# A change to a kernel

A Trainium2 kernel in Tile for eight cores. Each change is traced through the code before it is run; then its result is given, and at the end why.

## The inputs

From the reference program:

~~~python
D_MODEL = 1024
BATCH = 1
SEQ = 512
DEPTH = 1
N_META = 16
NORM_EPS = 1e-6
ATT_HEADS = 8
ATT_QK_DIM = 64
ATT_V_DIM = 2 * ATT_QK_DIM
ATT_QK_WIDTH = ATT_HEADS * 2 * ATT_QK_DIM
ATT_WIDTH = ATT_HEADS * ATT_V_DIM
Q_BLOCK = 128
DN_HEADS = 8
DN_K_DIM = 128
DN_V_DIM = 128
DN_KEY_WIDTH = DN_HEADS * DN_K_DIM
DN_WIDTH = DN_HEADS * DN_V_DIM
DN_CONV = 4
DN_CONV_CH = 2 * DN_KEY_WIDTH + DN_WIDTH
DN_CHUNK = 64
IN_SIZES = (ATT_QK_WIDTH, ATT_QK_WIDTH, ATT_WIDTH, ATT_WIDTH,
            DN_KEY_WIDTH, DN_KEY_WIDTH, DN_WIDTH, DN_WIDTH, DN_HEADS, DN_HEADS,
            D_MODEL, D_MODEL)
IN_DIM = sum(IN_SIZES)
kernel_name = 'hybrid_diffattn_gdn_block'
_drawn_inputs = setup_float32
def setup_float32(seed: int = 0) -> dict:
    key = jax.random.key(0)
    ks = jax.random.split(key, 20)
    nrm = jax.random.normal
    dt = jnp.exp(jax.random.uniform(ks[8], (DEPTH, DN_HEADS)) * (math.log(0.1) - math.log(0.001))
                 + math.log(0.001))
    return {
        'x': nrm(ks[0], (BATCH, SEQ, D_MODEL), jnp.float32),
        'meta_tokens': nrm(ks[1], (N_META, D_MODEL), jnp.float32),
        'norm_w': 1.0 + 0.02 * nrm(ks[2], (DEPTH, D_MODEL), jnp.float32),
        'w_in': nrm(ks[3], (DEPTH, D_MODEL, IN_DIM), jnp.float32) * D_MODEL ** -0.5,
        'lambda_q1': 0.1 * nrm(ks[4], (DEPTH, ATT_QK_DIM), jnp.float32),
        'lambda_k1': 0.1 * nrm(ks[5], (DEPTH, ATT_QK_DIM), jnp.float32),
        'lambda_q2': 0.1 * nrm(ks[6], (DEPTH, ATT_QK_DIM), jnp.float32),
        'lambda_k2': 0.1 * nrm(ks[7], (DEPTH, ATT_QK_DIM), jnp.float32),
        'attn_norm_w': 1.0 + 0.02 * nrm(ks[9], (DEPTH, ATT_V_DIM), jnp.float32),
        'conv_w': nrm(ks[10], (DEPTH, DN_CONV, DN_CONV_CH), jnp.float32) * DN_CONV ** -0.5,
        'a_log': jnp.log(jax.random.uniform(ks[11], (DEPTH, DN_HEADS), jnp.float32, 1.0, 16.0)),
        'dt_bias': dt + jnp.log(-jnp.expm1(-dt)),
        'dn_norm_w': 1.0 + 0.02 * nrm(ks[12], (DEPTH, DN_V_DIM), jnp.float32),
        'w_branch_attn': nrm(ks[13], (DEPTH, ATT_WIDTH, D_MODEL), jnp.float32) * ATT_WIDTH ** -0.5,
        'w_branch_delta': nrm(ks[14], (DEPTH, DN_WIDTH, D_MODEL), jnp.float32) * DN_WIDTH ** -0.5,
        'w_out': nrm(ks[15], (DEPTH, D_MODEL, D_MODEL), jnp.float32) * D_MODEL ** -0.5,
        'final_norm_w': 1.0 + 0.02 * nrm(ks[16], (D_MODEL,), jnp.float32),
    }
def setup_float32(seed=0):
    import zlib
    import numpy as np
    out = dict(_drawn_inputs(seed))
    spreads = {}
    factors = {'norm_w': 3.842,
     'lambda_k1': 7.321,
     'lambda_q2': 7.785,
     'lambda_k2': 2.936,
     'attn_norm_w': 8.0,
     'dn_norm_w': 8.0,
     'final_norm_w': 2.856}
    for name, (base, spread) in spreads.items():
        noise = np.random.default_rng([zlib.crc32(name.encode()), seed]).standard_normal(out[name].shape)
        drawn = base * np.exp(spread * noise) if base else spread * noise
        out[name] = __import__('jax').numpy.asarray(drawn.astype(out[name].dtype))
    for name, factor in factors.items():
        out[name] = (out[name] * factor).astype(out[name].dtype)
    return out
def setup_inputs():
    return {k: jnp.asarray(v).astype(jnp.bfloat16) for k, v in setup_float32(0).items()}
~~~

## The kernel

This version passes the check below. Parts that the changes do not touch are left out, as marked.

~~~python
import numpy as np
import ml_dtypes
from concourse import mybir
import concourse.bass as bass
A = mybir.AluOpType
AF = mybir.ActivationFunctionType
BF = mybir.dt.bfloat16
F32 = mybir.dt.float32
I32 = mybir.dt.int32
X = mybir.AxisListType.X
GROUPS = [list(range(8))]
OFF = dict(aq=0, ak=1024, av=2048, az=3072, dq=4096, dk=5120, dv=6144, dz=7168, ga=8208, gd=9232)
def input_shard_spec():
    return {}
def _consts():
# ... lines 16 to 18 left out
    parts = dict(
        U=(p <= c),
# ... lines 21 to 23 left out
        negm=np.where(c > p, -1e30, 0.0),
# ... lines 25 to 36 left out
    ident = (p == c).astype(ml_dtypes.bfloat16)
    return ident, cb, at
def kernel(tc, ins, outs):
    nc = tc.nc
    V, S, G, T = nc.vector, nc.scalar, nc.gpsimd, nc.tensor
    mm = T.matmul
# ... lines 43 to 45 left out
    cb_d = nc.inline_tensor(cb_np, name="cb_const")
    with (
        tc.sbuf_pool(name="sb", bufs=1) as sb,
        tc.sbuf_pool(name="wk", bufs=2) as wk,
# ... lines 50 to 56 stand in the diff
        def H(shape, dt=F32, name="ph"):
            return ph.tile(shape, dt, name=name, tag="h")
        def J(shape, dt=F32, name="pj"):
            return pa.tile(shape, dt, name=name, tag="a")
        def W(shape, dt, name):
            return sb.tile(shape, dt, name=name)
        def rsqrt(dst, src, n, w, iters=2):
            y, t = wk.tile([128, w], F32, name="nwy", tag=f"nwy{w}"), wk.tile([128, w], F32, name="nwt", tag=f"nwt{w}")
            y, t = y[0:n], t[0:n]
            V.tensor_scalar(out=y.bitcast(I32), in0=src.bitcast(I32), scalar1=-0.5, scalar2=float(0x5F3759DF), op0=A.mult, op1=A.add)
            for it in range(iters):
                V.tensor_tensor(out=t, in0=y, in1=y, op=A.mult)
                V.scalar_tensor_tensor(out=t, in0=t, scalar=-0.5, in1=src, op0=A.mult, op1=A.mult)
                V.scalar_tensor_tensor(out=dst if it == iters - 1 else y, in0=t, scalar=1.5, in1=y, op0=A.add, op1=A.mult)
        xt = W([128, 5, 1024], BF, "xt")
        ident = W([128, 128], BF, "ident")
        sm = W([32, 128], BF, "sm")
        cb = W([128, cb_np.shape[1]], BF, "cb")
        wdd = W([128, 8, 16], BF, "wdd")
        wv = w_in.rearrange("(k p) c -> p k c", p=128)
        sc = W([128, 2, 8], BF, "sc")
        lamv = W([128, 4, 64], BF, "lamv")
        V.memset(sm[:], 0.0)
        S.dma_start(out=ident[:], in_=id_d[:])
# ... lines 81 to 84 left out
        pid_v = nc.vector.partition_id()
# ... lines 86 to 89 left out
        G.dma_start(out=sm[20:21, :], in_=ins["attn_norm_w"][:, :])
        G.dma_start(out=sm[21:22, :], in_=ins["dn_norm_w"][:, :])
        G.dma_start(out=sc[:, 0, :], in_=ins["a_log"][0].partition_broadcast(128))
        G.dma_start(out=sc[:, 1, :], in_=ins["dt_bias"][0].partition_broadcast(128))
        wt = {}
# ... lines 95 to 99 left out
        for i, n in enumerate(("lambda_q1", "lambda_k1", "lambda_q2", "lambda_k2")):
            G.dma_start(out=lamv[:, i, :], in_=ins[n][0].partition_broadcast(128))
        for n in ("dv", "dq", "ak", "aq", "av", "az", "dz", "ga", "gd"):
            wload(n)
        for n, src in (("ba", "w_branch_attn"), ("bd", "w_branch_delta")):
            wt[n] = W([128, 8, 128], BF, "w_" + n)
            nc.sync.dma_start(out=wt[n][:], in_=ins[src][0].rearrange("(k p) c -> p k c", p=128)[:, :, bass.ds(pid * 128, 128)])
        xres = W([128, 2, 256], BF, "xres")
        fnw = W([128, 256], BF, "fnw")
        for q in range(4):
            nc.sync.dma_start(out=xres[32 * q:32 * q + 32, :, :], in_=x[0].rearrange("(h t) c -> t h c", h=2)[bass.ds(pid * 32, 32), :, 256 * q:256 * q + 256])
            nc.sync.dma_start(out=fnw[32 * q:32 * q + 32, :], in_=ins["final_norm_w"][256 * q:256 * q + 256].partition_broadcast(32))
        wo = W([128, 8, 1024], BF, "wo")
# ... lines 113 to 266 stand in the diff
        E = W([128, 4, 128], BF, "E")
        S.activation(out=E[:], in_=p[:], func=AF.Exp)
        V.tensor_tensor(out=E[:], in0=E[:], in1=C["U"].unsqueeze(1).to_broadcast([128, 4, 128]), op=A.mult)
        p = H([128, 32])
# ... lines 271 to 273 left out
        for j, m in enumerate(("U", "L", "ones")):
            hl(p[:, 5 * j:5 * j + 4], C[m], lambda i: gh[:, i, 0:4])
        hl(p[0:16, 9:10], C["L"][0:16, 0:16], lambda i: gh[0:16, i, 4:5])
        hl(p[0:16, 16:32], C["L"][0:16, 0:16], lambda i: Um[:, i, :])
        Em = W([16, 16], BF, "Em")
        S.activation(out=Em[:], in_=p[0:16, 16:32], func=AF.Exp)
        V.tensor_tensor(out=Em[:], in0=Em[:], in1=C["U"][0:16, 0:16], op=A.mult)
        ex = W([128, 3, 5], F32, "ex")
        S.activation(out=ex[:, :, 0:4], in_=p[:, 0:15].rearrange("p (a b) -> p a b", a=3)[:, :, 0:4], func=AF.Exp)
        S.activation(out=ex[0:16, 1, 4:5], in_=p[0:16, 9:10], func=AF.Exp)
        Ec = W([128, 5, 32], BF, "Ec")
        G.memset(Ec[:], 0.0)
        for q in range(4):
            qs = slice(32 * q, 32 * q + 32)
            V.tensor_copy(out=Ec[qs, 0:4, :], in_=E[qs, :, qs])
        V.tensor_copy(out=Ec[0:16, 4, 0:16], in_=Em[:])
        def bc(m):
            return C[m].unsqueeze(1).to_broadcast([128, 5, 32])
        Ec3 = W([128, 3, 5, 32], BF, "Ec3")
        for i, m in enumerate(("m8", "l8", "l16")):
            (V if i == 0 else G).tensor_tensor(out=Ec3[:, i], in0=Ec[:], in1=bc(m), op=A.mult)
        sqk = W([128, 528], BF, "sqk")
        p = P([128, 5])
        for h in range(3):
            hs = slice(256 * h, min(256 * h + 256, 528))
            V.tensor_tensor(out=sqk[:, hs], in0=kT[:, hs], in1=kT[:, hs], op=A.mult)
# ... lines 300 to 307 stand in the diff
        V.reciprocal(out=b[:], in_=ks[:])
        V.tensor_tensor(out=b[:], in0=b[:], in1=beta[:], op=A.mult)
        bE3 = W([128, 3, 5, 32], F32, "bE3")
        V.tensor_tensor(out=bE3[:, 0], in0=Ec3[:, 0], in1=b[:].unsqueeze(2).to_broadcast([128, 5, 32]), op=A.mult)
        pc = P([128, 5, 32])
        for n in range(5):
            for q in range(4):
                o = 128 * n + 32 * q if n < 4 else 512
                mm(pc[32 * q:32 * q + 32, n, :], lhsT=kT[:, o:o + 32], rhs=kT[:, o:o + 32], start=True, stop=True, tile_position=(0, 32 * q))
        def cp(name):
            return W([128, 2, 5, 32], BF, name)
        def tmm(pt, slot, lhs, ls, r, rs, start=True, stop=True):
            for n in range(5):
                for q in range(4):
                    qs = slice(32 * q, 32 * q + 32)
                    mm(pt[qs, slot, n, :], lhsT=lhs[qs, ls, n, :], rhs=r[qs, rs, n, :], start=start, stop=stop, tile_position=(32 * q, 32 * q))
        NM, PP = cp("NM"), cp("PP")
        V.tensor_tensor(out=NM[:, 0], in0=pc[:], in1=bE3[:, 0], op=A.mult)
        V.transpose(out=NM[:, 1].rearrange("p a b -> p (a b)"), in_=NM[:, 0].rearrange("p a b -> p (a b)"))
# ... lines 327 to 329 left out
        V.tensor_tensor(out=PP[:, 0], in0=bc("i32"), in1=NM[:, 0], op=A.subtract)
        V.tensor_tensor(out=PP[:, 1], in0=bc("i32"), in1=NM[:, 1], op=A.subtract)
        N2 = cp("N2")
        V.tensor_copy(out=N2[:, 0], in_=p[:, 0])
        S.copy(out=N2[:, 1], in_=p[:, 1])
# ... lines 335 to 344 left out
        S.copy(out=N4[:], in_=p4[:])
        V.tensor_tensor(out=P2[:], in0=PP[:], in1=pp[:], op=A.add)
        pp = P([128, 2, 5, 32])
        tmm(pp, 0, P2, 1, N4, 0)
        tmm(pp, 1, P2, 0, N4, 1)
        YT = cp("YT8")
        V.tensor_tensor(out=YT[:], in0=P2[:], in1=pp[:], op=A.add)
        for lev, Cu in ((8, C8), (16, C16)):
            pq = P([128, 1, 5, 32])
            tmm(pq, 0, Cu, 0, YT, 1)
            R = W([128, 1, 5, 32], BF, f"R{lev}")
            V.tensor_tensor(out=R[:, 0], in0=bc("i32"), in1=pq[:, 0], op=A.subtract)
# ... lines 357 to 365 stand in the diff
            for j in range(2):
                cs = slice(256 * h + 128 * j, 256 * h + 128 * j + 128)
                mm(p[:, j, :], lhsT=kT[:, cs], rhs=kT[:, cs], start=True, stop=True)
            for j in range(2):
                n = 2 * h + j
                V.scalar_tensor_tensor(out=NA[:, n, 0, :], in0=p[:, j, :], scalar=b[:, n:n + 1], in1=E[:, n, :], op0=A.mult, op1=A.mult)
        vT = conv(2, "dv", H)
        qT = conv(1, "dq", H)
        V.tensor_tensor(out=bk[:, 0:4], in0=b[:, 0:4], in1=ex[:, 1, 0:4], op=A.mult)
        V.tensor_tensor(out=bk[0:16, 4:5], in0=b[0:16, 4:5], in1=ex[0:16, 1, 4:5], op=A.mult)
        rk = W([128, 5], F32, "rk")
        rsqrt(rk[:], ks[:], 128, 5)
        V.scalar_tensor_tensor(out=vr_s[:], in0=rk[:], scalar=0.5, in1=ks[:], op0=A.mult, op1=A.mult)
        p = H([128, 512])
        for i in range(2):
            mm(p[:], lhsT=C["ones"], rhs=Uhl[:, i].rearrange("p a b -> p (a b)"), start=i == 0, stop=i == 1)
        egb = W([128, 512], BF, "egb")
        S.activation(out=egb[:], in_=p[:], func=AF.Exp)
# ... lines 384 to 386 left out
        pk, pv = H([128, 4, 128], BF), H([128, 4, 128], BF)
        for n in range(4):
            T.transpose(pk[:, n, :], kT[:, n * 128:n * 128 + 128], C["ident"])
        for n in range(4):
            T.transpose(pv[:, n, :], vT[:, n * 128:n * 128 + 128], C["ident"])
        def tb(a):
            return a.unsqueeze(2).to_broadcast([128, 4, 128])
# ... lines 394 to 400 stand in the diff
        V.tensor_scalar(out=kd_m[:], in0=pm[:, 0, :], scalar1=bk[0:16, 4:5], scalar2=None, op0=A.mult)
        V.tensor_scalar(out=rhs_m[:], in0=pm[:, 1, :], scalar1=vr_s[0:16, 4:5], scalar2=None, op0=A.mult)
        for h in range(2):
            p = H([128, 2, 128])
            for j in range(2):
                cs = slice(256 * h + 128 * j, 256 * h + 128 * j + 128)
                mm(p[:, j, :], lhsT=kT[:, cs], rhs=qT[:, cs], start=True, stop=True)
            for j in range(2):
                n = 2 * h + j
                V.scalar_tensor_tensor(out=NA[:, n, 1, :], in0=p[:, j, :], scalar=b[:, n:n + 1], in1=E[:, n, :], op0=A.mult, op1=A.mult)
        qe = W([128, 512], BF, "qe")
# ... lines 412 to 425 stand in the diff
                lo, hi = slice(o, o + bsz), slice(o + bsz, o + 2 * bsz)
                for n in range(4):
                    mm(pq[hi, n, :], lhsT=NA[lo, n, 0, hi], rhs=Tl[lo, n, lo], start=True, stop=True, tile_position=(o, o + bsz))
            Qt = W([128, 4, bsz], BF, f"Qt{bsz}")
            for o in pairs:
                hi = slice(o + bsz, o + 2 * bsz)
                if o:
                    S.copy(out=Qt[hi], in_=pq[hi])
                else:
                    V.tensor_copy(out=Qt[hi], in_=pq[hi])
            py, pt = P([128, 4, bsz]), P([128, 4, bsz])
            for o in pairs:
                lo, hi = slice(o, o + bsz), slice(o + bsz, o + 2 * bsz)
                for n in range(4):
                    mm(py[lo, n, :], lhsT=Qt[hi, n, :], rhs=Y[hi, n, hi], start=True, stop=True, tile_position=(o + bsz, o))
                    if bsz == 32 and o == 0:
                        mm(pt[hi, n, :], lhsT=Y[hi, n, hi], rhs=Qt[hi, n, :], start=True, stop=True, tile_position=(o + bsz, o + bsz))
            for o in pairs:
                lo, hi = slice(o, o + bsz), slice(o + bsz, o + 2 * bsz)
                if bsz == 32 and o == 0:
# ... lines 446 to 452 stand in the diff
        p = P([128, 128])
        mm(p[:], lhsT=kd_m[:], rhs=xs_m[:], start=True, stop=True)
        V.tensor_copy(out=St[:, 0, :], in_=p[:])
        xs = W([128, 4, 2, 128], BF, "xs")
        An = W([128, 4, 128], BF, "An")
        Qe = W([128, 512], BF, "Qe")
        for h in range(2):
            p = P([128, 2, 2, 128])
            for j in range(2):
                n = 2 * h + j
                mm(p[:, j, :, :].rearrange("p a b -> p (a b)"), lhsT=Y[:, n, :], rhs=rhs[:, n, :, :], start=True, stop=True)
            S.copy(out=xs[:, 2 * h:2 * h + 2, 1, :], in_=p[:, :, 1, :])
# ... lines 465 to 486 left out
        V.tensor_scalar(out=epq[:], in0=pq[:], scalar1=1.28e-4, scalar2=5.12e-10, op0=A.mult, op1=A.add)
        def head_norm(po, ssn, eps, n0, n1, og, zg, ws, alloc):
            w = n1 - n0
            m2, r = wk.tile([128, w], F32, name="m2", tag=f"m2{w}"), wk.tile([128, w], F32, name="hr", tag=f"hr{w}")
            V.scalar_tensor_tensor(out=m2[:], in0=ssn, scalar=1.0 / 128, in1=eps, op0=A.mult, op1=A.add)
            rsqrt(r[:], m2[:], 128, w)
            on = wk.tile([128, w, 128], BF, name="on", tag=f"on{w}")
            V.tensor_tensor(out=on[:], in0=po, in1=r[:].unsqueeze(2).to_broadcast([128, w, 128]), op=A.mult)
            pt = alloc([128, w, 128], BF)
            for j in range(w):
                T.transpose(pt[:, j, :], on[:, j, :], C["ident"])
            V.scalar_tensor_tensor(out=og, in0=pt[:].rearrange("p a b -> p (a b)"), scalar=ws[:, 0:1], in1=zg[:, n0 * 128:n1 * 128], op0=A.mult, op1=A.mult)
        lp = W([128, 2, 64], F32, "lp")
        V.tensor_tensor(out=lp[:, 0, :], in0=lamv[:, 0, :], in1=lamv[:, 1, :], op=A.mult)
        V.tensor_tensor(out=lp[:, 1, :], in0=lamv[:, 2, :], in1=lamv[:, 3, :], op=A.mult)
        lexp, nlam = W([128, 2], F32, "lexp"), W([128, 1], F32, "nlam")
        V.reduce_sum(out=lexp[:], in_=lp[:], axis=X)
        S.activation(out=lexp[:], in_=lexp[:], func=AF.Exp)
# ... lines 505 to 532 stand in the diff
            kx = 128 * (i + 1)
# ... lines 534 to 568 stand in the diff
            pd = wk.tile([128, 528], BF, name="pd", tag="pd")
            V.scalar_tensor_tensor(out=pd[:, 0:K], in0=pb[1][:, 0:K], scalar=rc[:, 0:1], in1=pb[0][:, 0:K], op0=A.mult, op1=A.add)
            pt = J([128, 5, 128], BF)
            for t in range(i + 1):
                T.transpose(pt[:, t, :], pd[:, t * 128:(t + 1) * 128], C["ident"])
# ... lines 574 to 602 stand in the diff
                cc.wait_inc(cc.sems[0], inc, acquire=[dst])
# ... lines 604 to 610 stand in the diff
        ev_d = []
        for h in range(2):
            hs = slice(256 * h, 256 * h + 256)
            po = P([128, 2, 128])
            for j in range(2):
                n = 2 * h + j
                cs = slice(n * 128, n * 128 + 128)
                mm(po[:, j, :], lhsT=NA[:, n, 1, :], rhs=xs[:, n, 0, :], start=True, stop=False)
                mm(po[:, j, :], lhsT=Qe[:, cs], rhs=St[:, n, :], start=False, stop=True)
                S.activation(out=junk[:, 0:128], in_=po[:, j, :], func=AF.Square, accum_out=ssd[:, n:n + 1])
            e = W([128, 8, 256], BF, f"ev_d{h}")
            ogh = W([128, 256], BF, f"ogh{h}")
            head_norm(po[:], ssd[:, 2 * h:2 * h + 2], epq[:, 2 * h:2 * h + 2], 2 * h, 2 * h + 2, ogh[:], zg["dz"], wd_s, H)
            gather(e[:], ogh[:])
            ev_d.append(e)
        for h in range(2):
            hs = slice(256 * h, 256 * h + 256)
# ... lines 628 to 632 left out
        for h in range(2):
            hs = slice(256 * h, 256 * h + 256)
# ... lines 635 to 642 left out
            with tc.collective(replica_groups=GROUPS, shared_outs=[m_all[:]], sems=1) as cc:
                inc = cc.remote_dma_broadcast_einops(m_all[:], mT[:], remote_sem=cc.sems[0], rearrange="R p S f -> S p R f")
# ... lines 645 to 667 left out
~~~

## The check

Each version is built for the chip and then run in the instruction-level simulator with its race detector on. The run must end, and the outputs must be finite and agree with the reference within bounds. A version can fail by a data race, a semaphore race, a deadlock, NaN or inf, wrong values, a read of memory that it has not written, or a refusal by the build. The simulator fills memory that was never written with NaN and refuses most reads of bytes that still belong to an earlier tile. Tile gives a tile its slot at its first write; tiles of one tag take their slots in the order in which the code first writes them, while other ready work may be reordered; a deadlock over slots is found when the kernel is built.

## Change 1, to the kernel above

~~~diff
--- before.py
+++ after.py
@@ -50,7 +50,7 @@
         tc.psum_pool(name="pg", bufs=2) as pg,
         tc.psum_pool(name="ph", bufs=2) as ph,
         tc.psum_pool(name="pa", bufs=1) as pa,
-        tc.psum_pool(name="psc", bufs=1) as psc,
+        tc.psum_pool(name="psc", bufs=3) as psc,
     ):
         def P(shape, dt=F32, name="pg"):
             return pg.tile(shape, dt, name=name, tag="g")
@@ -113,154 +113,211 @@
         nc.sync.dma_start(out=wo[:], in_=ins["w_out"][0].rearrange("(k p) c -> p k c", p=128))
         C = {k: cb[:, a:b] for k, (a, b) in at.items()}
         C["ident"] = ident[:]
-        onesb = W([128, 128], BF, "onesb")
-        V.memset(onesb[:], 1.0)
-        wz = W([128, 512], BF, "wz")
-        V.memset(wz[:], 0.0)
-        pw = J([128, 512])
-        for i in range(9):
-            mm(pw[:], lhsT=wz[:, 0:128], rhs=wz[:], start=True, stop=True)
-        one1 = W([128, 1], F32, "one1")
-        V.memset(one1[:], 1.0)
-        lnj = W([128, 1], F32, "lnj")
-        S.activation(out=lnj[:], in_=one1[:], func=AF.Exp)
-        pA = psc.tile([128, 6, 512], BF, name="pA", tag="s")
-        pB = P([128, 2, 512], BF)
-        pM = H([128, 8, 16], BF)
-        for t in range(4):
-            for k in range(8):
-                d = pA[:, k, t * 128:(t + 1) * 128] if k < 6 else pB[:, k - 6, t * 128:(t + 1) * 128]
-                T.transpose(d, xt[:, t, k * 128:(k + 1) * 128], C["ident"])
-        for k in range(8):
-            T.transpose(pM[:, k, :], xt[0:16, 4, k * 128:(k + 1) * 128], ident[0:16, 0:16])
-        p = P([128, 32], BF)
-        T.transpose(p[:], sm[:], ident[0:32, 0:32])
-        cw = W([128, 32], F32, "cw")
-        V.tensor_copy(out=cw[:], in_=p[:])
-        nw = cw[:, 0:8]
-        wa_s, wd_s = W([128, 1], F32, "wa_s"), W([128, 1], F32, "wd_s")
-        V.tensor_scalar(out=wa_s[:], in0=cw[:, 20:21], scalar1=0.4, scalar2=None, op0=A.mult)
-        V.tensor_scalar(out=wd_s[:], in0=cw[:, 21:22], scalar1=0.5, scalar2=None, op0=A.mult)
-        ss = W([128, 5], F32, "ss")
-        V.memset(ss[:], 1.0)
-        junk, junk2 = W([128, 1024], BF, "junk"), W([128, 1024], BF, "junk2")
-        for t in range(5):
-            n = 128 if t < 4 else 16
-            if t in (1, 4):
-                V.scalar_tensor_tensor(out=junk2[0:n, :], in0=xt[0:n, t, :], scalar=1.0, in1=xt[0:n, t, :], op0=A.mult, op1=A.mult, accum_out=ss[0:n, t:t + 1])
-            else:
-                S.activation(out=junk[0:n, :], in_=xt[0:n, t, :], func=AF.Square, accum_out=ss[0:n, t:t + 1])
-        hnT = W([128, 8, 528], BF, "hnT")
-        V.tensor_tensor(out=hnT[:, :, 512:528], in0=pM[:], in1=nw.unsqueeze(2).to_broadcast([128, 8, 16]), op=A.mult)
-        for k in range(8):
-            src = pA[:, k, :] if k < 6 else pB[:, k - 6, :]
-            if k in (3, 7):
-                S.activation(out=hnT[:, k, 0:512], in_=src, func=AF.Copy, scale=nw[:, k:k + 1])
-            else:
-                V.tensor_scalar(out=hnT[:, k, 0:512], in0=src, scalar1=nw[:, k:k + 1], scalar2=None, op0=A.mult)
-        V.tensor_scalar(out=ss[:], in0=ss[:], scalar1=1.0 / 1024, scalar2=1e-6, op0=A.mult, op1=A.add)
-        rstd = W([128, 5], F32, "rstd")
-        rsqrt(rstd[:], ss[:], 128, 5)
-        rh, rl = W([128, 5], BF, "rh"), W([128, 5], F32, "rl")
-        V.tensor_copy(out=rh[:], in_=rstd[:])
-        V.tensor_tensor(out=rl[:], in0=rstd[:], in1=rh[:], op=A.subtract)
-        dg = W([128, 2, 528], BF, "dg")
-        for i, r in enumerate((rstd, rl)):
-            for t in range(4):
-                V.tensor_scalar(out=dg[:, i, 128 * t:128 * t + 128], in0=C["ident"], scalar1=r[:, t:t + 1], scalar2=None, op0=A.mult)
-            V.tensor_scalar(out=dg[0:16, i, 512:528], in0=ident[0:16, 0:16], scalar1=r[0:16, 4:5], scalar2=None, op0=A.mult)
-        rbc = W([128, 528], F32, "rbc")
-        p, pm = P([128, 512]), P([128, 16])
-        for i in range(2):
-            mm(p[:], lhsT=onesb[:], rhs=dg[:, i, 0:512], start=i == 0, stop=i == 1)
-            mm(pm[:], lhsT=onesb[0:16, :], rhs=dg[0:16, i, 512:528], start=i == 0, stop=i == 1)
-        S.copy(out=rbc[:, 0:512], in_=p[:])
-        S.copy(out=rbc[:, 512:528], in_=pm[:])
-        diag = W([128, 12, 128], BF, "diag")
-        for j in range(12):
-            G.tensor_scalar(out=diag[:, j, :], in0=C["ident"], scalar1=cw[:, 8 + j:9 + j], scalar2=None, op0=A.mult)
-        ea = W([128, 8], F32, "ea")
-        S.activation(out=ea[:], in_=sc[:, 0, :], func=AF.Exp)
-        nea, dtb = W([128, 1], F32, "nea"), W([128, 1], F32, "dtb")
-        V.tensor_scalar(out=nea[:], in0=ea[:, bass.ds(pid_v, 1)], scalar1=-1.0, scalar2=None, op0=A.mult)
-        V.tensor_copy(out=dtb[:], in_=sc[:, 1, bass.ds(pid_v, 1)])
-        wdo = W([128, 8, 2], BF, "wdo")
-        V.tensor_copy(out=wdo[:, :, 0:1], in_=wdd[:, :, bass.ds(pid_v + 8, 1)])
-        V.tensor_copy(out=wdo[:, :, 1:2], in_=wdd[:, :, bass.ds(pid_v, 1)])
         def pidx(n):
             return (128, slice(n * 128, n * 128 + 128)) if n < 4 else (16, slice(512, 528))
-        pdd = H([128, 5, 2])
-        for t in range(5):
-            n, cs = pidx(t)
-            for k in range(8):
-                mm(pdd[0:n, t, :], lhsT=hnT[:, k, cs], rhs=wdo[:, k, :], start=k == 0, stop=k == 7)
-        dd = W([128, 5, 2], F32, "dd")
-        V.memset(dd[:], 0.0)
-        V.tensor_tensor(out=dd[:, 0:4, :], in0=pdd[:, 0:4, :], in1=rstd[:, 0:4].unsqueeze(2).to_broadcast([128, 4, 2]), op=A.mult)
-        V.tensor_scalar(out=dd[0:16, 4, :], in0=pdd[0:16, 4, :], scalar1=rstd[0:16, 4:5], scalar2=None, op0=A.mult)
-        z2 = W([128, 2, 5], F32, "z2")
-        V.tensor_scalar(out=z2[:, 0, :], in0=dd[:, :, 0], scalar1=dtb[:, 0:1], scalar2=None, op0=A.add)
-        V.tensor_scalar(out=z2[:, 1, :], in0=dd[:, :, 1], scalar1=-1.0, scalar2=None, op0=A.mult)
-        u, y, t2, sp = (W([128, 2, 5], F32, n) for n in ("sp_u", "sp_y", "sp_t", "sp"))
-        S.activation(out=t2[:], in_=z2[:], func=AF.Abs)
-        S.activation(out=u[:], in_=t2[:], func=AF.Exp, scale=-1.0)
-        V.tensor_scalar(out=y[:], in0=u[:], scalar1=-0.30685, scalar2=1.0, op0=A.mult, op1=A.add)
-        V.tensor_tensor(out=y[:], in0=y[:], in1=u[:], op=A.mult)
-        for it in range(2):
-            S.activation(out=t2[:], in_=y[:], func=AF.Exp, scale=-1.0)
-            V.scalar_tensor_tensor(out=t2[:], in0=u[:], scalar=1.0, in1=t2[:], op0=A.add, op1=A.mult)
-            V.scalar_tensor_tensor(out=y[:], in0=t2[:], scalar=-1.0, in1=y[:], op0=A.add, op1=A.add)
-        V.scalar_tensor_tensor(out=sp[:], in0=z2[:], scalar=0.0, in1=y[:], op0=A.max, op1=A.add)
-        g = W([128, 5], F32, "g")
-        V.tensor_scalar(out=g[:], in0=sp[:, 0, :], scalar1=nea[:, 0:1], scalar2=None, op0=A.mult)
-        beta = W([128, 5], F32, "beta")
-        S.activation(out=beta[:], in_=sp[:, 1, :], func=AF.Exp, scale=-1.0)
-        def proj(name, meta, alloc):
-            w = wt[name]
+        def proj(name, alloc, src=None, order=range(8)):
             p = alloc([128, 512])
-            for k in range(8):
-                mm(p[:], lhsT=w[:, k, :], rhs=hnT[:, k, 0:512], start=k == 0, stop=k == 7)
-            return p, proj_m(name, alloc) if meta else None
+            order = list(order)
+            for k in order:
+                mm(p[:], lhsT=wt[name][:, k, :], rhs=(src or hnT)[:, k, 0:512], start=k == order[0], stop=k == order[-1])
+            return p
         def proj_m(name, alloc):
             pm = alloc([128, 16])
             for k in range(8):
                 mm(pm[:], lhsT=wt[name][:, k, :], rhs=hnT[:, k, 512:528], start=k == 0, stop=k == 7)
             return pm
-        c0 = {}
+        c0, pads, ths = {}, {}, {}
+        def conv_in(n, p, pm, r, rm):
+            pad = pads[n] = W([128, 532], BF, "pad_" + n)
+            V.memset(pad[:, 0:3], 0.0)
+            V.tensor_tensor(out=pad[:, 3:19], in0=pm[:], in1=rm, op=A.mult)
+            V.tensor_tensor(out=pad[:, 19:531], in0=p[:], in1=r, op=A.mult)
+            c0[n] = W([128, 544], BF, "c_" + n)
+            V.memset(c0[n][:, 528:544], 0.0)
+            ths[n] = wk.tile([128, 528], F32, name="th", tag="th")
+        def conv_half(s, n, h, p):
+            hs, pad, th = slice(256 * h, 256 * h + 256), pads[n], ths[n]
+            for t in range(4):
+                mm(p[:, hs], lhsT=diag[:, 4 * s + t, :], rhs=pad[:, 16 + t + 256 * h:272 + t + 256 * h], start=t == 0, stop=t == 3)
+            S.activation(out=th[:, hs], in_=p[:, hs], func=AF.Tanh, scale=0.5)
+        def silu_half(n, h, p):
+            hs = slice(256 * h, 256 * h + 256)
+            V.scalar_tensor_tensor(out=c0[n][:, hs], in0=ths[n][:, hs], scalar=1.0, in1=p[:, hs], op0=A.add, op1=A.mult)
+        def conv_meta(s, n, pm):
+            for t in range(4):
+                mm(pm[:], lhsT=diag[:, 4 * s + t, :], rhs=pads[n][:, t:16 + t], start=t == 0, stop=t == 3)
+            S.activation(out=ths[n][:, 512:528], in_=pm[:], func=AF.Tanh, scale=0.5)
+        def silu_meta(n, pm):
+            V.scalar_tensor_tensor(out=c0[n][:, 512:528], in0=ths[n][:, 512:528], scalar=1.0, in1=pm[:], op0=A.add, op1=A.mult)
+        hnT = W([128, 8, 528], BF, "hnT")
+        rbc = W([128, 528], F32, "rbc")
+        diag = W([128, 12, 128], BF, "diag")
+        ENG = mybir.EngineType
+        with tc.manual_schedule(engines={ENG.PE, ENG.DVE, ENG.Activation}):
+            wz = W([128, 512], BF, "wz")
+            V.memset(wz[:], 0.0)
+            pw = J([128, 512])
+            def warm(n):
+                for i in range(n):
+                    mm(pw[:], lhsT=wz[:, 0:128], rhs=wz[:], start=True, stop=True)
+            warm(5)
+            one1, lnj = W([128, 1], F32, "one1"), W([128, 1], F32, "lnj")
+            V.memset(one1[:], 1.0)
+            S.activation(out=lnj[:], in_=one1[:], func=AF.Exp)
+            ss = W([128, 5], F32, "ss")
+            V.memset(ss[:], 1.0)
+            onesb = W([128, 128], BF, "onesb")
+            V.memset(onesb[:], 1.0)
+            dd = W([128, 5, 2], F32, "dd")
+            V.memset(dd[:], 0.0)
+            ks = W([128, 5], F32, "ks")
+            V.memset(ks[:], 1.0)
+            junk, junk2 = W([128, 1024], BF, "junk"), W([128, 1024], BF, "junk2")
+            pA = [psc.tile([128, 2, 512], BF, name="pA", tag="s") for _ in range(3)]
+            pA.append(P([128, 2, 512], BF))
+            pM = H([128, 8, 16], BF)
+            for t in range(4):
+                for k in range(8):
+                    T.transpose(pA[k // 2][:, k % 2, t * 128:(t + 1) * 128], xt[:, t, k * 128:(k + 1) * 128], C["ident"])
+                if t == 1:
+                    V.scalar_tensor_tensor(out=junk2[:], in0=xt[:, t, :], scalar=1.0, in1=xt[:, t, :], op0=A.mult, op1=A.mult, accum_out=ss[:, t:t + 1])
+                else:
+                    S.activation(out=junk[:], in_=xt[:, t, :], func=AF.Square, accum_out=ss[:, t:t + 1])
+            for k in range(8):
+                T.transpose(pM[:, k, :], xt[0:16, 4, k * 128:(k + 1) * 128], ident[0:16, 0:16])
+            V.scalar_tensor_tensor(out=junk2[0:16, :], in0=xt[0:16, 4, :], scalar=1.0, in1=xt[0:16, 4, :], op0=A.mult, op1=A.mult, accum_out=ss[0:16, 4:5])
+            p = P([128, 32], BF)
+            T.transpose(p[:], sm[:], ident[0:32, 0:32])
+            warm(5)
+            cw = W([128, 32], F32, "cw")
+            V.tensor_copy(out=cw[:], in_=p[:])
+            nw = cw[:, 0:8]
+            def ev(k):
+                src = pA[k // 2][:, k % 2, :]
+                if k in (1, 4, 7):
+                    S.activation(out=hnT[:, k, 0:512], in_=src, func=AF.Copy, scale=nw[:, k:k + 1])
+                else:
+                    V.tensor_scalar(out=hnT[:, k, 0:512], in0=src, scalar1=nw[:, k:k + 1], scalar2=None, op0=A.mult)
+            ev(0)
+            ev(1)
+            rstd = W([128, 5], F32, "rstd")
+            ry, rt_ = W([128, 5], F32, "ry"), W([128, 5], F32, "rt")
+            steps = [
+                lambda: V.tensor_scalar(out=ss[:], in0=ss[:], scalar1=1.0 / 1024, scalar2=1e-6, op0=A.mult, op1=A.add),
+                lambda: V.tensor_scalar(out=ry[:].bitcast(I32), in0=ss[:].bitcast(I32), scalar1=-0.5, scalar2=float(0x5F3759DF), op0=A.mult, op1=A.add),
+            ]
+            for it in range(2):
+                steps += [
+                    lambda: V.tensor_tensor(out=rt_[:], in0=ry[:], in1=ry[:], op=A.mult),
+                    lambda: V.scalar_tensor_tensor(out=rt_[:], in0=rt_[:], scalar=-0.5, in1=ss[:], op0=A.mult, op1=A.mult),
+                    lambda d=rstd if it else ry: V.scalar_tensor_tensor(out=d[:], in0=rt_[:], scalar=1.5, in1=ry[:], op0=A.add, op1=A.mult),
+                ]
+            ev(2)
+            ev(4)
+            steps.pop(0)()
+            ev(3)
+            ev(7)
+            steps.pop(0)()
+            V.tensor_tensor(out=hnT[:, :, 512:528], in0=pM[:], in1=nw.unsqueeze(2).to_broadcast([128, 8, 16]), op=A.mult)
+            steps.pop(0)()
+            ev(5)
+            steps.pop(0)()
+            ev(6)
+            p_dk = proj("dk", P, order=(0, 1, 2, 4, 3, 7, 5, 6))
+            pm_dk = proj_m("dk", H)
+            wdo = W([128, 8, 2], BF, "wdo")
+            steps.pop(0)()
+            V.tensor_copy(out=wdo[:, :, 0:1], in_=wdd[:, :, bass.ds(pid_v + 8, 1)])
+            steps.pop(0)()
+            V.tensor_copy(out=wdo[:, :, 1:2], in_=wdd[:, :, bass.ds(pid_v, 1)])
+            steps.pop(0)()
+            steps.pop(0)()
+            rhl, rl = W([128, 2, 5], BF, "rhl"), W([128, 5], F32, "rl")
+            V.tensor_copy(out=rhl[:, 0, :], in_=rstd[:])
+            V.tensor_tensor(out=rl[:], in0=rstd[:], in1=rhl[:, 0, :], op=A.subtract)
+            V.tensor_copy(out=rhl[:, 1, :], in_=rl[:])
+            dg, dgm = W([128, 2, 4, 128], BF, "dg"), W([16, 2, 16], BF, "dgm")
+            for i in range(2):
+                V.tensor_tensor(out=dg[:, i], in0=ident[:].unsqueeze(1).to_broadcast([128, 4, 128]), in1=rhl[:, i, 0:4].unsqueeze(2).to_broadcast([128, 4, 128]), op=A.mult)
+            V.tensor_tensor(out=dgm[:], in0=ident[0:16, 0:16].unsqueeze(1).to_broadcast([16, 2, 16]), in1=rhl[0:16, :, 4:5].to_broadcast([16, 2, 16]), op=A.mult)
+            pr = psc.tile([128, 512], F32, name="pr", tag="s")
+            prm = psc.tile([128, 16], F32, name="prm", tag="s")
+            pdd = psc.tile([128, 5, 2], F32, name="pdd", tag="s")
+            def dds(ts):
+                for t in ts:
+                    n, cs = pidx(t)
+                    for k in range(8):
+                        mm(pdd[0:n, t, :], lhsT=hnT[:, k, cs], rhs=wdo[:, k, :], start=k == 0, stop=k == 7)
+            dds((0, 1, 2, 3, 4))
+            for i in range(2):
+                mm(pr[:], lhsT=onesb[:], rhs=dg[:, i].rearrange("p a b -> p (a b)"), start=i == 0, stop=i == 1)
+            for i in range(2):
+                mm(prm[:], lhsT=onesb[0:16, :], rhs=dgm[:, i, :], start=i == 0, stop=i == 1)
+            S.copy(out=rbc[:, 0:512], in_=pr[:])
+            S.copy(out=rbc[:, 512:528], in_=prm[:])
+            V.tensor_tensor(out=dd[:, 0:4, :], in0=pdd[:, 0:4, :], in1=rstd[:, 0:4].unsqueeze(2).to_broadcast([128, 4, 2]), op=A.mult)
+            V.tensor_scalar(out=dd[0:16, 4, :], in0=pdd[0:16, 4, :], scalar1=rstd[0:16, 4:5], scalar2=None, op0=A.mult)
+            ea = W([128, 8], F32, "ea")
+            S.activation(out=ea[:], in_=sc[:, 0, :], func=AF.Exp)
+            nea, dtb = W([128, 1], F32, "nea"), W([128, 1], F32, "dtb")
+            V.tensor_copy(out=dtb[:], in_=sc[:, 1, bass.ds(pid_v, 1)])
+            z2 = W([128, 2, 5], F32, "z2")
+            V.tensor_scalar(out=z2[:, 0, :], in0=dd[:, :, 0], scalar1=dtb[:, 0:1], scalar2=None, op0=A.add)
+            V.tensor_scalar(out=z2[:, 1, :], in0=dd[:, :, 1], scalar1=-1.0, scalar2=None, op0=A.mult)
+            u, y, t2, sp = (W([128, 2, 5], F32, n) for n in ("sp_u", "sp_y", "sp_t", "sp"))
+            S.activation(out=t2[:], in_=z2[:], func=AF.Abs)
+            S.activation(out=u[:], in_=t2[:], func=AF.Exp, scale=-1.0)
+            conv_in("dk", p_dk, pm_dk, rbc[:, 0:512], rbc[:, 512:528])
+            V.tensor_scalar(out=y[:], in0=u[:], scalar1=-0.30685, scalar2=1.0, op0=A.mult, op1=A.add)
+            V.tensor_tensor(out=y[:], in0=y[:], in1=u[:], op=A.mult)
+            S.activation(out=t2[:], in_=y[:], func=AF.Exp, scale=-1.0)
+            V.tensor_scalar(out=nea[:], in0=ea[:, bass.ds(pid_v, 1)], scalar1=-1.0, scalar2=None, op0=A.mult)
+            V.scalar_tensor_tensor(out=t2[:], in0=u[:], scalar=1.0, in1=t2[:], op0=A.add, op1=A.mult)
+            V.scalar_tensor_tensor(out=y[:], in0=t2[:], scalar=-1.0, in1=y[:], op0=A.add, op1=A.add)
+            pcv, pcm = P([128, 512]), H([128, 16])
+            conv_half(0, "dk", 0, pcv)
+            S.activation(out=t2[:], in_=y[:], func=AF.Exp, scale=-1.0)
+            conv_half(0, "dk", 1, pcv)
+            silu_half("dk", 0, pcv)
+            V.scalar_tensor_tensor(out=t2[:], in0=u[:], scalar=1.0, in1=t2[:], op0=A.add, op1=A.mult)
+            V.scalar_tensor_tensor(out=y[:], in0=t2[:], scalar=-1.0, in1=y[:], op0=A.add, op1=A.add)
+            V.scalar_tensor_tensor(out=sp[:], in0=z2[:], scalar=0.0, in1=y[:], op0=A.max, op1=A.add)
+            g, beta = W([128, 5], F32, "g"), W([128, 5], F32, "beta")
+            V.tensor_scalar(out=g[:], in0=sp[:, 0, :], scalar1=nea[:, 0:1], scalar2=None, op0=A.mult)
+            S.activation(out=beta[:], in_=sp[:, 1, :], func=AF.Exp, scale=-1.0)
+            conv_meta(0, "dk", pcm)
+            silu_half("dk", 1, pcv)
+            silu_meta("dk", pcm)
+            kT = c0["dk"]
+        for j in range(12):
+            G.tensor_scalar(out=diag[:, j, :], in0=C["ident"], scalar1=cw[:, 8 + j:9 + j], scalar2=None, op0=A.mult)
+        hn2 = W([128, 8, 528], BF, "hn2")
+        for k in range(8):
+            G.tensor_tensor(out=hn2[:, k, :], in0=hnT[:, k, :], in1=rbc[:], op=A.mult)
+        wa_s, wd_s = W([128, 1], F32, "wa_s"), W([128, 1], F32, "wd_s")
+        V.tensor_scalar(out=wa_s[:], in0=cw[:, 20:21], scalar1=0.4, scalar2=None, op0=A.mult)
+        V.tensor_scalar(out=wd_s[:], in0=cw[:, 21:22], scalar1=0.5, scalar2=None, op0=A.mult)
         def conv(s, n, alloc):
-            p, pm = proj(n, True, alloc)
-            pad = W([128, 532], BF, "pad_" + n)
-            V.memset(pad[:, 0:3], 0.0)
-            V.tensor_tensor(out=pad[:, 3:19], in0=pm[:], in1=rbc[:, 512:528], op=A.mult)
-            V.tensor_tensor(out=pad[:, 19:531], in0=p[:], in1=rbc[:, 0:512], op=A.mult)
-            c0[n] = c = W([128, 544], BF, "c_" + n)
-            V.memset(c[:, 528:544], 0.0)
-            th = wk.tile([128, 528], F32, name="th", tag="th")
-            p = alloc([128, 2, 256])
+            p, pm = proj(n, alloc), proj_m(n, alloc)
+            conv_in(n, p, pm, rbc[:, 0:512], rbc[:, 512:528])
+            p = alloc([128, 512])
             for h in range(2):
-                hs = slice(256 * h, 256 * h + 256)
-                for t in range(4):
-                    mm(p[:, h, :], lhsT=diag[:, 4 * s + t, :], rhs=pad[:, 16 + t + 256 * h:272 + t + 256 * h], start=t == 0, stop=t == 3)
-                S.activation(out=th[:, hs], in_=p[:, h, :], func=AF.Tanh, scale=0.5)
-                V.scalar_tensor_tensor(out=c[:, hs], in0=th[:, hs], scalar=1.0, in1=p[:, h, :], op0=A.add, op1=A.mult)
+                conv_half(s, n, h, p)
+                silu_half(n, h, p)
             if n != "dq":
                 pm = alloc([128, 16])
-                for t in range(4):
-                    mm(pm[:], lhsT=diag[:, 4 * s + t, :], rhs=pad[:, t:16 + t], start=t == 0, stop=t == 3)
-                S.activation(out=th[:, 512:528], in_=pm[:], func=AF.Tanh, scale=0.5)
-                V.scalar_tensor_tensor(out=c[:, 512:528], in0=th[:, 512:528], scalar=1.0, in1=pm[:], op0=A.add, op1=A.mult)
-            return c
-        kT = conv(0, "dk", P)
+                conv_meta(s, n, pm)
+                silu_meta(n, pm)
+            return c0[n]
         gh, gl = W([128, 2, 5], BF, "gh"), W([128, 5], F32, "gl")
         V.tensor_copy(out=gh[:, 0, :], in_=g[:])
         V.tensor_tensor(out=gl[:], in0=g[:], in1=gh[:, 0, :], op=A.subtract)
         V.tensor_copy(out=gh[:, 1, :], in_=gl[:])
         Uhl = W([128, 2, 4, 128], BF, "Uhl")
         Um = W([16, 2, 16], BF, "Um")
-        for i, r in enumerate((g, gl)):
-            for n in range(4):
-                V.tensor_scalar(out=Uhl[:, i, n, :], in0=C["U"], scalar1=r[:, n:n + 1], scalar2=None, op0=A.mult)
-            V.tensor_scalar(out=Um[:, i, :], in0=C["U"][0:16, 0:16], scalar1=r[0:16, 4:5], scalar2=None, op0=A.mult)
+        for i in range(2):
+            V.tensor_tensor(out=Uhl[:, i], in0=C["U"].unsqueeze(1).to_broadcast([128, 4, 128]), in1=gh[:, i, 0:4].unsqueeze(2).to_broadcast([128, 4, 128]), op=A.mult)
+        V.tensor_tensor(out=Um[:], in0=C["U"][0:16, 0:16].unsqueeze(1).to_broadcast([16, 2, 16]), in1=gh[0:16, :, 4:5].to_broadcast([16, 2, 16]), op=A.mult)
         p = H([128, 4, 128])
         for i in range(2):
             mm(p[:].rearrange("p a b -> p (a b)"), lhsT=C["L"], rhs=Uhl[:, i].rearrange("p a b -> p (a b)"), start=i == 0, stop=i == 1)
@@ -300,8 +357,6 @@
         for n in range(5):
             m, cs = pidx(n)
             mm(p[0:m, n:n + 1], lhsT=sqk[:, cs], rhs=C["ones"][:, 0:1], start=True, stop=True)
-        ks = W([128, 5], F32, "ks")
-        V.memset(ks[:], 1.0)
         V.tensor_scalar(out=ks[:, 0:4], in0=p[:, 0:4], scalar1=4e-6, scalar2=None, op0=A.add)
         V.tensor_scalar(out=ks[0:16, 4:5], in0=p[0:16, 4:5], scalar1=4e-6, scalar2=None, op0=A.add)
         b, bk, vr_s = W([128, 5], F32, "b"), W([128, 5], F32, "bk"), W([128, 5], F32, "vr_s")
@@ -357,9 +412,20 @@
             py = P([128, 2, 5, 32])
             tmm(py, 0, R, 0, YT, 0)
             tmm(py, 1, YT, 0, R, 0)
+            if lev == 16:
+                break
             YT = cp(f"YT{2 * lev}")
             V.tensor_copy(out=YT[:, 0], in_=py[:, 0])
             S.copy(out=YT[:, 1], in_=py[:, 1])
+        Y, Tl = W([128, 4, 128], BF, "Y"), W([128, 4, 128], BF, "Tl")
+        G.memset(Y[:], 0.0)
+        G.memset(Tl[:], 0.0)
+        for q in (0, 2, 1, 3):
+            qs = slice(32 * q, 32 * q + 32)
+            S.copy(out=Tl[qs, :, qs], in_=py[qs, 1, 0:4, :])
+            V.tensor_copy(out=Y[qs, :, qs], in_=py[qs, 0, 0:4, :])
+        Ym = W([16, 16], BF, "Ym")
+        S.copy(out=Ym[:], in_=py[0:16, 0, 4, 0:16])
         NA = W([128, 4, 2, 128], BF, "NA")
         for h in range(2):
             p = H([128, 2, 128])
@@ -394,7 +460,8 @@
         for n in range(4):
             S.activation(out=rhs[:, n, 1, :], in_=pk[:, n, :], func=AF.Copy, scale=ex[:, 0, n:n + 1])
         V.tensor_tensor(out=kd[:], in0=pk[:], in1=tb(bk[:, 0:4]), op=A.mult)
-        V.tensor_tensor(out=rhs[:, :, 0, :], in0=pv[:], in1=tb(vr_s[:, 0:4]), op=A.mult)
+        for n in range(4):
+            S.activation(out=rhs[:, n, 0, :], in_=pv[:, n, :], func=AF.Copy, scale=vr_s[:, n:n + 1])
         pm = H([16, 2, 128], BF)
         T.transpose(pm[:, 0, :], kT[:, 512:528], C["ident"])
         T.transpose(pm[:, 1, :], vT[:, 512:528], C["ident"])
@@ -412,14 +479,6 @@
         G.tensor_tensor(out=qe[:], in0=qT[:, 0:512], in1=egb[:], op=A.mult)
         sqq = W([128, 512], BF, "sqq")
         G.tensor_tensor(out=sqq[:], in0=qT[:, 0:512], in1=qT[:, 0:512], op=A.mult)
-        Y = W([128, 4, 128], BF, "Y")
-        Tl = W([128, 4, 128], BF, "Tl")
-        G.memset(Y[:], 0.0)
-        G.memset(Tl[:], 0.0)
-        for q in range(4):
-            qs = slice(32 * q, 32 * q + 32)
-            V.tensor_copy(out=Y[qs, :, qs], in_=YT[qs, 0, 0:4, :])
-            S.copy(out=Tl[qs, :, qs], in_=YT[qs, 1, 0:4, :])
         for bsz, pairs in ((32, (0, 64)), (64, (0,))):
             pq = P([128, 4, bsz])
             for o in pairs:
@@ -446,7 +505,7 @@
                     S.mul(out=Tl[hi, :, lo], in_=pt[hi], mul=-1.0)
                 V.tensor_scalar(out=Y[lo, :, hi], in0=py[lo], scalar1=-1.0, scalar2=None, op0=A.mult)
         p = P([16, 128])
-        mm(p[:], lhsT=YT[0:16, 0, 4, 0:16], rhs=rhs_m[:], start=True, stop=True)
+        mm(p[:], lhsT=Ym[:], rhs=rhs_m[:], start=True, stop=True)
         xs_m = W([16, 128], BF, "xs_m")
         V.tensor_copy(out=xs_m[:], in_=p[:])
         St = W([128, 5, 128], BF, "St")
@@ -505,28 +564,27 @@
         V.tensor_tensor(out=nlam[:], in0=lexp[:, 1:2], in1=lexp[:, 0:1], op=A.subtract)
         V.tensor_scalar(out=nlam[:], in0=nlam[:], scalar1=-0.2, scalar2=None, op0=A.add)
         akT, aqT = W([128, 528], BF, "akT"), W([128, 512], BF, "aqT")
-        p, _ = proj("ak", False, J)
+        p = proj("ak", J)
         V.tensor_tensor(out=akT[:, 0:512], in0=p[:], in1=rbc[:, 0:512], op=A.mult)
         pm = proj_m("ak", J)
         V.tensor_tensor(out=akT[:, 512:528], in0=pm[:], in1=rbc[:, 512:528], op=A.mult)
-        p, _ = proj("aq", False, J)
+        p = proj("aq", J)
         V.tensor_tensor(out=aqT[:], in0=p[:], in1=rbc[:, 0:512], op=A.mult)
         aqz = W([128, 2, 128], BF, "aqz")
         G.memset(aqz[:], 0.0)
         for m in range(2):
             ms = slice(64 * m, 64 * m + 64)
-            V.tensor_copy(out=aqz[ms, m, :], in_=aqT[ms, 384:512])
+            S.copy(out=aqz[ms, m, :], in_=aqT[ms, 384:512])
         va, va_m = W([128, 4, 128], BF, "va"), W([16, 128], BF, "va_m")
         p = J([128, 4, 128])
         for t in range(4):
             for k in range(8):
-                mm(p[:, t, :], lhsT=hnT[:, k, pidx(t)[1]], rhs=wt["av"][:, k, :], start=k == 0, stop=k == 7)
-        for t in range(4):
-            S.activation(out=va[:, t, :], in_=p[:, t, :], func=AF.Copy, scale=rstd[:, t:t + 1])
+                mm(p[:, t, :], lhsT=hn2[:, k, pidx(t)[1]], rhs=wt["av"][:, k, :], start=k == 0, stop=k == 7)
+        S.copy(out=va[:], in_=p[:])
         pm = J([16, 128])
         for k in range(8):
-            mm(pm[:], lhsT=hnT[:, k, 512:528], rhs=wt["av"][:, k, :], start=k == 0, stop=k == 7)
-        V.tensor_scalar(out=va_m[:], in0=pm[:], scalar1=rstd[0:16, 4:5], scalar2=None, op0=A.mult)
+            mm(pm[:], lhsT=hn2[:, k, 512:528], rhs=wt["av"][:, k, :], start=k == 0, stop=k == 7)
+        S.copy(out=va_m[:], in_=pm[:])
         o_a = W([128, 4, 128], F32, "o_a")
         ssa, s0s = W([128, 4], F32, "ssa"), W([128, 4], F32, "s0s")
         for i in range(4):
@@ -534,35 +592,35 @@
             K = kx + 16
             qs = slice(i * 128, i * 128 + 128)
             mx, nb, rs, rc = (wk.tile([128, 2], F32, name=a, tag=a) for a in ("mx", "nb", "rs", "rc"))
-            s = psc.tile([128, 1536], F32, name="s", tag="s")
-            B0 = 512 if i < 3 else K
+            sps = []
             for m in range(2):
-                ms, tp, o = slice(64 * m, 64 * m + 64), (64 * m, 0), m * B0
-                aq = aqT[ms, qs]
-                if i == 3:
-                    ms, tp, aq = slice(0, 128), None, aqz[:, m, :]
-                def seg(c0_, c1_, kcol, **kw):
-                    while c0_ < c1_:
-                        e = min(c1_, (c0_ // 512 + 1) * 512)
-                        mm(s[:, c0_:e], lhsT=aq, rhs=akT[ms, kcol:kcol + e - c0_], tile_position=tp, **kw)
-                        kcol += e - c0_
-                        c0_ = e
+                ms, tp = slice(64 * m, 64 * m + 64), (64 * m, 0)
+                s = psc.tile([128, 512], F32, name="s", tag="s")
                 if i:
-                    seg(o, o + 128 * i, 0, start=True, stop=True)
-                d0, d1 = o + 128 * i, o + kx
-                cut = min(d1, (d0 // 512 + 1) * 512)
-                for a0, a1 in ((d0, cut), (cut, d1)):
-                    if a0 < a1:
-                        mm(s[:, a0:a1], lhsT=aq, rhs=akT[ms, 128 * i + a0 - d0:128 * i + a1 - d0], start=True, stop=False, tile_position=tp)
-                        mm(s[:, a0:a1], lhsT=C["ident"], rhs=C["negm"][:, a0 - d0:a1 - d0], start=False, stop=True)
-                seg(o + kx, o + K, 512, start=True, stop=True)
-            V.reduce_max(out=mx[:], in_=s[:, 0:2 * B0].rearrange("p (a b) -> p a b", a=2)[:, :, 0:K], axis=X)
+                    mm(s[:, 0:128 * i], lhsT=aqT[ms, qs], rhs=akT[ms, 0:128 * i], start=True, stop=True, tile_position=tp)
+                mm(s[:, 128 * i:kx], lhsT=aqT[ms, qs], rhs=akT[ms, qs], start=True, stop=False, tile_position=tp)
+                mm(s[:, 128 * i:kx], lhsT=C["ident"], rhs=C["negm"], start=False, stop=True)
+                if i < 3:
+                    mm(s[:, kx:K], lhsT=aqT[ms, qs], rhs=akT[ms, 512:528], start=True, stop=True, tile_position=tp)
+                V.reduce_max(out=mx[:, m:m + 1], in_=s[:, 0:min(K, 512)], axis=X)
+                sps.append(s)
+            if i == 3:
+                s2 = psc.tile([128, 2, 16], F32, name="s2", tag="s")
+                for m in range(2):
+                    mm(s2[:, m, :], lhsT=aqz[:, m, :], rhs=akT[:, 512:528], start=True, stop=True)
+                mx2, rs2 = W([128, 2], F32, "mx2"), W([128, 2], F32, "rs2")
+                V.reduce_max(out=mx2[:], in_=s2[:], axis=X)
+                V.tensor_tensor(out=mx[:], in0=mx[:], in1=mx2[:], op=A.max)
             V.tensor_scalar(out=nb[:], in0=mx[:], scalar1=-0.125, scalar2=None, op0=A.mult)
             pb = []
             for m in range(2):
                 e = wk.tile([128, 528], BF, name=f"pr{m}", tag=f"pr{m}")
-                S.activation(out=e[:, 0:K], in_=s[:, m * B0:m * B0 + K], func=AF.Exp, scale=0.125, bias=nb[:, m:m + 1], accum_out=rs[:, m:m + 1])
+                S.activation(out=e[:, 0:min(K, 512)], in_=sps[m][:, 0:min(K, 512)], func=AF.Exp, scale=0.125, bias=nb[:, m:m + 1], accum_out=rs[:, m:m + 1])
+                if i == 3:
+                    S.activation(out=e[:, 512:528], in_=s2[:, m, :], func=AF.Exp, scale=0.125, bias=nb[:, m:m + 1], accum_out=rs2[:, m:m + 1])
                 pb.append(e)
+            if i == 3:
+                V.tensor_tensor(out=rs[:], in0=rs[:], in1=rs2[:], op=A.add)
             V.reciprocal(out=rc[:, 1:2], in_=rs[:, 1:2])
             V.scalar_tensor_tensor(out=rc[:, 0:1], in0=rc[:, 1:2], scalar=nlam[:, 0:1], in1=rs[:, 0:1], op0=A.mult, op1=A.mult)
             V.scalar_tensor_tensor(out=s0s[:, i:i + 1], in0=rs[:, 0:1], scalar=1e-6, in1=rs[:, 0:1], op0=A.mult, op1=A.mult)
@@ -574,29 +632,26 @@
             T.transpose(pt[0:16, 4, :], pd[:, kx:K], C["ident"])
             pT, pTm = wk.tile([128, 4, 128], BF, name="pT", tag="pT"), wk.tile([16, 128], BF, name="pTm", tag="pTm")
             S.copy(out=pT[:, 0:i + 1, :], in_=pt[:, 0:i + 1, :])
-            V.tensor_copy(out=pTm[:], in_=pt[0:16, 4, :])
+            S.copy(out=pTm[:], in_=pt[0:16, 4, :])
             po = J([128, 128])
             for t in range(i + 1):
                 mm(po[:], lhsT=pT[:, t, :], rhs=va[:, t, :], start=t == 0, stop=False)
             mm(po[:], lhsT=pTm[:], rhs=va_m[:], start=False, stop=True)
-            V.tensor_copy(out=o_a[:, i, :], in_=po[:])
-            S.activation(out=junk[:, 0:128], in_=po[:], func=AF.Square, accum_out=ssa[:, i:i + 1])
-        zg = {}
+            S.copy(out=o_a[:, i, :], in_=po[:])
+            S.activation(out=junk[:, 0:128], in_=o_a[:, i, :], func=AF.Square, accum_out=ssa[:, i:i + 1])
+        zg, sg = {}, {}
         for n in ("az", "dz"):
-            p, _ = proj(n, False, J)
-            th = wk.tile([128, 512], BF, name="thz", tag="thz")
-            zz = wk.tile([128, 512], F32, name="zz", tag="zz")
-            V.tensor_tensor(out=zz[:], in0=p[:], in1=rbc[:, 0:512], op=A.mult)
-            S.activation(out=th[:], in_=zz[:], func=AF.Tanh, scale=0.5)
+            p = proj(n, H, hn2)
+            th, z = wk.tile([128, 512], BF, name="thz", tag="thz"), wk.tile([128, 512], BF, name="zz", tag="zz")
+            S.activation(out=th[:], in_=p[:], func=AF.Tanh, scale=0.5)
+            S.copy(out=z[:], in_=p[:])
             zg[n] = W([128, 512], BF, "zg_" + n)
-            V.scalar_tensor_tensor(out=zg[n][:], in0=th[:], scalar=1.0, in1=zz[:], op0=A.add, op1=A.mult)
-        sg = {}
+            G.tensor_tensor(out=th[:], in0=th[:], in1=z[:], op=A.mult)
+            G.tensor_tensor(out=zg[n][:], in0=th[:], in1=z[:], op=A.add)
         for n in ("ga", "gd"):
-            p, _ = proj(n, False, J)
-            zz = wk.tile([128, 512], F32, name="zz", tag="zz")
-            V.tensor_tensor(out=zz[:], in0=p[:], in1=rbc[:, 0:512], op=A.mult)
+            p = proj(n, H, hn2)
             sg[n] = W([128, 512], BF, "sg_" + n)
-            S.activation(out=sg[n][:], in_=zz[:], func=AF.Tanh, scale=0.5)
+            S.activation(out=sg[n][:], in_=p[:], func=AF.Tanh, scale=0.5)
         def gather(dst, src):
             with tc.collective(replica_groups=GROUPS, shared_outs=[dst], sems=1) as cc:
                 inc = cc.remote_dma_broadcast_einops(dst, src, remote_sem=cc.sems[0], repeat="R p f -> S p R f")
@@ -604,7 +659,7 @@
         pairf = W([128, 128], F32, "pairf")
         G.tensor_copy(out=pairf[:], in_=C["pair"])
         og_a, ev_a = W([128, 512], BF, "og_a"), W([128, 8, 512], BF, "ev_a")
-        head_norm(o_a[:], ssa[:], s0s[:], 0, 4, og_a[:], zg["az"], wa_s, J)
+        head_norm(o_a[:], ssa[:], s0s[:], 0, 4, og_a[:], zg["az"], wa_s, H)
         gather(ev_a[:], og_a[:])
         ssd = W([128, 4], F32, "ssd")
         mg = W([128, 512], F32, "mg")
~~~

### Trace

1. The hunks in order.
- Pools: `psc` goes from bufs=1 to bufs=3 (PSUM, tag "s").
- Prologue: moved into `with tc.manual_schedule(engines={ENG.PE, ENG.DVE, ENG.Activation})`. It touches `pA` (now four tiles), `hnT`, `rstd`, `dg`, `dgm`, `pr`, `prm`, `pdd`, `dd`, `beta` and the dk conv. `hnT`, `rbc` and `diag` are declared before the block. The `diag` fill and the new `hn2` stand after it.
- `Uhl`/`Um`: built from bf16 `gh` in broadcast ops.
- `ks`: its allocation and memset move into the block.
- Level 16: the loop breaks early, and `Y`, `Tl`, `Ym` are filled from PSUM `py`.
- `rhs`: slot 0 moves to ScalarE in four ops.
- The old `Y`/`Tl` fill is removed, and the `xs_m` matmul takes `Ym`.
- Attention: one "s" tile per map, plus `s2` for i == 3; `va` comes from `hn2`.
- Gates: `proj(n, H, hn2)`, with GpSimd products for `zg`. `head_norm` takes `H`.

2. PSUM space. The tag "s" before was `[128, 1536]` F32, 6144 bytes or three banks in one slot. Now the largest tiles are `[128, 2, 512]` BF and `[128, 512]` F32, 2048 bytes each, so three slots are three banks. With pg 2, ph 2 and pa 1 the sum is 8 banks, which is all of PSUM. It fits.

3. Slots inside the block, where the written order binds. `pA[0..2]` take the three "s" slots, and `pA[3]` takes pg slot 0. `p` (for `cw`) takes pg slot 1. `p_dk` is the third pg tile and needs `p` or `pA[3]` free; the reader of `p` is the `cw` copy and those of `pA[3]` are ev(6) and ev(7), all written before `proj("dk", ...)`. `pcv` is fourth and needs the other of these two slots free, which the `cw` copy and ev(6) and ev(7) give. In ph: `pM`, `pm_dk`, then `pcm`, which needs `pM` read; the `hnT[:, :, 512:528]` multiply is earlier. `pr`, `prm`, `pdd` need all of `pA[0..2]` read, and ev(0) to ev(5) precede them. No slot cycle shows.

4. The `steps` list. It holds 2 + 2*3 = 8 lambdas. The pops: after ev(4), after ev(7), after the meta multiply, after ev(5), after `wdo` is declared, after the first `wdo` copy, and two more after the second copy. That is 8. The default `d=rstd if it else ry` binds early, so the eighth writes `rstd`. `rhl` reads `rstd` after it. The Newton iteration is the same as `rsqrt`.

5. `proj` order (0, 1, 2, 4, 3, 7, 5, 6): `start=k == order[0]` is true at 0 and `stop` at 6. One start and one stop per group. Groups in `pdd` run one after another for t = 0 to 4, so a later start clears only bits of finished groups; the Trainium skill's PSUM page says a first matmul clears bits and not data.

6. The conv in the block. Question: who writes `diag` before its first read? `diag = W([128, 12, 128], BF, "diag")` only declares it. Inside the block, `conv_half(0, "dk", 0, pcv)` issues, for t = 0 to 3, `mm(p[:, hs], lhsT=diag[:, 4 * s + t, :], ...)`, reading `diag[:, 0..3, :]`. `conv_half(0, "dk", 1, pcv)` and `conv_meta(0, "dk", pcm)` read the same four slices.

The only printed writer is `G.tensor_scalar(out=diag[:, j, :], in0=C["ident"], scalar1=cw[:, 8 + j:9 + j], ...)` under `for j in range(12):`. That loop is at the indentation of the `with`, below `kT = c0["dk"]`, so its instructions are traced after all twelve dk conv matmuls. Those matmuls come to 4 + 4 + 4.

7. Question: could the omission of GpSimd from `engines=` let the fill run first? Dependencies come from the access history as the instructions are traced. When the conv matmul is traced, `diag` has no writer, so no read-after-write edge can be made. The later fill finds an earlier reader and gets a write-after-read edge, so it is ordered behind the conv. Leaving GpSimd free in the schedule does not reverse that edge. Question: could the fill have been an earlier trace through a helper? `conv_in` writes `pads`, `c0` and `ths`; `ev` writes `hnT`; none writes `diag`. The removed block had the fill before `kT = conv(0, "dk", P)`; the new text has moved it behind. The first conv therefore reads bytes never written.

8. What the reader would meet: `diag` may also have no slot at that read, since a slot comes with the first write. Whether the builder stops there, names an unresolvable order, or the simulator meets unwritten bytes is a question of report; the cause is a read before any write. NaN fill would flow through `pcv` into Tanh and `kT`, but the read itself comes first.

9. Other late writers, same test. `rbc`: `S.copy(out=rbc[:, 0:512], in_=pr[:])` and the 512:528 copy precede `conv_in`. `hn2` is filled after `rbc` and `hnT` and before `proj(..., hn2)`; both operands are in SBUF, so GpSimd may read them. `ks` memset precedes its later writes. `cw` is written before `ev`. `nea` reads `ea`, written above it. These close.

10. `Y`, `Tl`, `Ym`. At lev 16 the break leaves `py` live; slots 0 and 1 hold what the YT32 copies took. The copies go quadrant to same quadrant, after `G.memset` of both. ScalarE and VectorE read one bank of `py`; the language serialises same-bank pairs of two engines, so no collision. `Ym` holds `py[0:16, 0, 4, 0:16]`, the value that `YT[0:16, 0, 4, 0:16]` had. This closes.

11. Attention. i = 0: K = 144, two "s" tiles. i = 2: kx = 384, K = 400, three segments. i = 3: kx = 512, K = 528, the tile holds 512 columns and the 16 meta keys go to `s2`, so three slots are live at once against bufs=3. The max merges through `mx2`, and the sum through `rs2`. `e[:, 0:512]` and `e[:, 512:528]` cover K. The masked group finishes before the next start in the bank. This closes.

12. Gates. `hn2` carries `rbc`, so `p` is already normalised for `zg` and `sg`, and `th*z + z` equals `(th + 1)*z`. GpSimd reads only SBUF `th` and `z`. `va` from `hn2` needs no `rstd` scale. This closes.

13. Weighing. One fault is certain on every schedule: the dk conv reads `diag[:, 0:4, :]` with the only fill traced after it. Nothing else found precedes it. The forecast is a read of memory never written, with a smaller chance that the builder reports it as a blocked order.

Verdict before the run: it reads memory that it has not written, or goes out of bounds (chance of passing: 4 in 100).

### Result

The version read memory that it had not written, or went out of bounds.

~~~text
concourse.bass_interp.WorkerFailure: Worker process crashed during simulation: 1 (exit code 1), 2 (exit code 1), 3 (exit code 1), 4 (exit code 1), 5 (exit code 1), 6 (exit code 1), 7 (exit code 1), 8 (exit code 1)
Worker 1 raised RuntimeError: Attempt to read data for sbuf tensor diag_182 (id: 30) accessed memory that's uninitialized
(The other workers' errors are in this exception's `raised`, and on stderr.)
~~~

## Trying a fix

Step 6 already found this fault. The message's sbuf tensor diag_182 is the tile `diag`: the four dk slices are read inside the block, while the `for j in range(12):` fill stands below it. A repair has to put the fill after the `cw` copy and before `conv_half(0, "dk", 0, pcv)`.

~~~diff
--- before.py
+++ after.py
@@ -193,4 +193,6 @@
             V.tensor_copy(out=cw[:], in_=p[:])
             nw = cw[:, 0:8]
+            for j in range(12):
+                G.tensor_scalar(out=diag[:, j, :], in0=C["ident"], scalar1=cw[:, 8 + j:9 + j], scalar2=None, op0=A.mult)
             def ev(k):
                 src = pA[k // 2][:, k % 2, :]
@@ -290,6 +292,4 @@
             silu_meta("dk", pcm)
             kT = c0["dk"]
-        for j in range(12):
-            G.tensor_scalar(out=diag[:, j, :], in0=C["ident"], scalar1=cw[:, 8 + j:9 + j], scalar2=None, op0=A.mult)
         hn2 = W([128, 8, 528], BF, "hn2")
         for k in range(8):
~~~

The fill is now traced after its source `cw` and before the first conv, so the matmuls wait for GpSimd's writes. The tiles and space totals do not change. GpSimd stays outside `engines=`, and its work touches only `diag`, `cw` and `ident`, each the only tile of its tag, so no slot cycle should arise. The remaining risk is a fault that the first one hid in the new attention, gate or `Y`/`Tl` code, or a block that does not take an engine it does not name. Chance of passing: 84 in 100.

The patched version passed the check.

The pass confirms that the place of the fill was the fault: the patched version differs in nothing else, though it was not run on a chip. It cures the fault, because the matmuls now have an earlier write to wait for, and adds no order beyond that. It gives up no part of the change. Slices 4 to 11 could have stayed below the block, since only slices 0 to 3 are read inside it; that split was not run.

## Why change 1 failed

The deciding rule comes from the code's order: a read gets a read-after-write edge only from a write traced before it, and a write traced later is ordered behind the read. Before the change the fill stood ahead of `kT = conv(0, "dk", P)`, and that protected the same read. A chip would use whatever those bytes held as convolution weights, so `kT` would likely be wrong (inferred, not run).

The trace in hindsight. The forecast was right. Step 6 decided it, by asking who writes `diag` before its first read; step 7 closed the escape that a free GpSimd queue could run the fill first. The result settles step 8's doubt about the report: the kernel was built, and the simulator refused the read, so the lack of a first write did not stop the builder. The patched version, differing only in the fill's place, also bears out the closures in steps 2 to 5 and 9 to 12 as far as the check goes. No second fault showed.

To carry over. When a block is moved ahead in a Tile kernel and a buffer's declaration is hoisted above it, check that the buffer's fill, not just its declaration, is traced before the first read in the moved block.
